# A change to a kernel

A Trainium2 kernel in raw Bass. Each change is traced through the code before it is run; then its result is given, and at the end why.

## The inputs

From the reference program:

~~~python
D_MODEL = 1024
BATCH = 1
SEQ = 512
DEPTH = 1
CHUNK = 64
Q_BLOCK = 128
MEM_LEN = 256
EPS = 1e-6
SSM_WIDTH = D_MODEL
SSM_GROUP = 16
SSM_GROUPS = SSM_WIDTH // SSM_GROUP
SSM_STATE = 64
DT_MIN = 1e-3
DT_MAX = 1e-1
DA_HEADS = 8
DA_HEAD_DIM = D_MODEL // (2 * DA_HEADS)
DA_V_DIM = 2 * DA_HEAD_DIM
DA_QK_WIDTH = DA_HEADS * 2 * DA_HEAD_DIM
DA_WIDTH = DA_HEADS * DA_V_DIM
ROPE_THETA = 10000.0
XA_HEADS = 4
XA_HEAD_DIM = D_MODEL // XA_HEADS
D_FF = 4 * D_MODEL
COL_SSM = SSM_WIDTH
COL_Q = COL_SSM + DA_QK_WIDTH
COL_K = COL_Q + DA_QK_WIDTH
COL_V = COL_K + DA_WIDTH
IN_COLS = COL_V + 2 * D_MODEL
F32 = jnp.float32
DEPTH_2 = 2
N_BRANCH = 4
BRANCH_WIDTH = D_MODEL // N_BRANCH
HEAD_DIM = 64
NSA_HEADS = BRANCH_WIDTH // HEAD_DIM
NSA_CMP_LEN = 32
NSA_CMP_STRIDE = 16
NSA_CMP_HIDDEN = 2 * HEAD_DIM
NSA_SEL_LEN = 64
NSA_N_SEL = 16
NSA_WINDOW = 512
NSA_FORCE_BONUS = 1.0e4
POOL_WINDOWS = (2, 4, 8, 16)
POOL_GROUP = BRANCH_WIDTH // len(POOL_WINDOWS)
CONV_WIDTH = 3
def setup_inputs(seed=0):
    out = dict(first_inputs(seed))
    for name, value in second_inputs(seed + 1).items():
        if name != "x":
            out[name + "_2"] = value
    return out
def setup_inputs(seed=0):
    import zlib
    import numpy as np
    out = dict(_drawn_inputs(seed))
    spreads = {}
    factors = {'b_gate': 8.0,
     'ssm_lambda_re': 64.0,
     'ssm_lambda_im': 26.776,
     'ssm_log_dt': 27.16,
     'ssm_b_re': 38.184,
     'ssm_b_im': 37.8,
     'ssm_c_re': 37.68,
     'ssm_c_im': 37.496,
     'b_glu': 8.0,
     'da_lambda_k2': 2.72,
     'fox_f_bias_2': 34.28,
     'cmp_pos_2': 7.67,
     'cmp_b1_2': 43.005,
     'cmp_b2_2': 25.975,
     'pool_scale_2': 2.956}
    for name, (base, spread) in spreads.items():
        noise = np.random.default_rng([zlib.crc32(name.encode()), seed]).standard_normal(out[name].shape)
        drawn = base * np.exp(spread * noise) if base else spread * noise
        out[name] = __import__('jax').numpy.asarray(drawn.astype(out[name].dtype))
    for name, factor in factors.items():
        out[name] = (out[name] * factor).astype(out[name].dtype)
    return out
~~~

## The kernel

This version passes the check below. Parts that the changes do not touch are left out, as marked.

~~~python
from contextlib import ExitStack
import numpy as np
import concourse.bass as bass
from concourse import mybir
F32 = mybir.dt.float32
F32R = mybir.dt.float32r
ALU = mybir.AluOpType
ACT = mybir.ActivationFunctionType
AX = mybir.AxisListType
P = 128
D = 1024
T = 512
KT = D // P
TT = T // P
MEM = 256
EPS = 1e-6
# ... lines 17 to 22 left out
LO, HI = 16, 32
# ... lines 24 to 26 left out
LAYERS = 2
NH = 4
CMP_LEN, CMP_STRIDE = 32, 16
NC = (T - CMP_LEN) // CMP_STRIDE + 1
NBR = 4
Q_U, Q_HEAD, Q_GB = 0, 2, 10
Q_GLU, Q_DA, Q_SSM, Q_MIX = 12, 14, 16, 18
Q_KX, Q_VX, Q_XQ, Q_XO = 20, 22, 24, 26
Q_FF, Q_L2 = 28, 44
FF_ORDER = ((1, 0), (1, 1), (2, 0), (1, 2), (2, 1), (1, 3), (2, 2), (2, 3))
S_H0, S_YSG, S_YA, S_MEMN, S_YS2, S_MG, S_HX, S_OX, S_HF, S_L2 = (KT * i for i in range(10))
S_H, S_OBR, S_ACC, SL = (KT * i for i in range(4))
QL = 19
Q_END = Q_L2 + LAYERS * QL
V_MIX_PRE, V_BGATE, V_SSMD, V_BGLU, V_MIX_POST = 0, 8, 24, 32, 40
# ... lines 42 to 45 left out
L_NORM, L_POOL, L_CONV, L_FBIAS, L_B1, L_B2K = 0, 8, 10, 16, 17, 19
L_END = 20
C_ID, C_CAUSAL, C_CHUNK, C_SWAP = 0, 128, 256, 384
# ... lines 49 to 54 left out
def build(nc, x_in, mem_in, weights, vecs, lvecs, consts, rope1, rope2, b_pad, c_pad,
          cmp_w1, cmp_pos, cmp_w2k, cmp_w2v, cmp_b2v, pool_w, out):
    ctx = ExitStack()
    with ctx:
# ... lines 59 to 64 left out
        def rounded(name, home, first, n, width=T):
            t = nc.alloc_sbuf_tensor_at(name, [P, n * width], F32R, offset=place[home] + 4 * T * first)
            return t[:, :].rearrange("p (k t) -> p k t", k=n, t=width)
        def sem(name):
            return ctx.enter_context(nc.semaphore(name))
        def sems(name, n):
            return [sem(f"{name}{i}") for i in range(n)]
        def blocks(ap, n, width=T):
            return ap.rearrange("p (k t) -> p k t", k=n, t=width)
        X = blocks(sb("residual", KT * T)[:, :], KT)
# ... lines 75 to 79 left out
        U = blocks(U_[:, :], KT)
        R = sb("wide_region", 32 * T)
        RB = blocks(R[:, :], 32)
        R3 = sb("work_region", 16 * T)
        WB = blocks(R3[:, :], 16)
# ... lines 85 to 90 left out
        LVEC = sb("layer_vectors", L_END)
        CON = sb("constants", C_END)
        SMALL = sb("small", 240)
        ident = CON[:, C_ID:C_ID + P]
        ones = SMALL[:, 0:1]
        VAR, R0, RT, RSTD = SMALL[:, 4:8], SMALL[:, 8:12], SMALL[:, 12:16], SMALL[:, 16:20]
        HALF = SMALL[:, 20:52]
        HVAR, HR0, HRT, HRS = (SMALL[:, 52 + 32 * i:84 + 32 * i] for i in range(4))
        NMAX, RSUM, RINV = SMALL[:, 180:184], SMALL[:, 184:188], SMALL[:, 188:192]
        LAMP, LAME, NLAM, HN08 = SMALL[:, 192:194], SMALL[:, 194:196], SMALL[:, 196:197], SMALL[:, 197:198]
        ONE_ROW = SMALL[0:1, 200:232]
        bank = [ctx.enter_context(nc.psum_tensor(f"bank{i}", [P, T], F32)) for i in range(8)]
        TMP = [WB[:, i, :] for i in range(4)]
        ROT = [[WB[:, 6 + 2 * d + c, :] for c in range(2)] for d in range(2)]
        SS = [[WB[:, 10 + 2 * d + c, :] for c in range(2)] for d in range(2)]
        PTMP = [WB[:, 14 + c, :] for c in range(2)]
# ... lines 107 to 110 left out
        LOT = V_[:, 0:1024].rearrange("p (n c i) -> p n c i", n=PAIRS, c=2)
        HIT = V_[:, 1024:3072].rearrange("p (n c j) -> p n c j", n=PAIRS, c=2)
# ... lines 113 to 117 left out
        W_HEADS = weight_parts("head_weight", "wide_region", 8)
        W_MAIN = weight_parts("weight", "attention_work", 0)
        H1_HI, H1_LO = rounded("h1_hi", "normed", 0, 8), rounded("h1_lo", "residual", 0, 8)
        YSG_HI, YSG_LO = rounded("gelu_hi", "wide_region", 24, 8), rounded("gelu_lo", "work_region", 0, 8)
        YA_HI, YA_LO = rounded("ya_hi", "work_region", 8, 8), rounded("ya_lo", "wide_region", 16, 8)
        MEMN_HI, MEMN_LO = rounded("memn_hi", "normed", 0, KT, MEM), rounded("memn_lo", "normed", 4, KT, MEM)
        YS2_HI, YS2_LO = rounded("ys2_hi", "wide_region", 24, 8), rounded("ys2_lo", "u_region", 0, 8)
        MG_HI, MG_LO = rounded("mg_hi", "v_region", 0, 8), rounded("mg_lo", "work_region", 0, 8)
        HX_HI, HX_LO = rounded("hx_hi", "wide_region", 16, 8), rounded("hx_lo", "wide_region", 8, 8)
        OX_HI, OX_LO = rounded("ox_hi", "v_region", 0, 8), rounded("ox_lo", "normed", 0, 8)
        H_HI, H_LO = rounded("h_hi", "v_region", 0, 8), rounded("h_lo", "normed", 0, 8)
        F_HI = [rounded(f"ff_hi{i}", "wide_region", 16 * i + 8, 8) for i in range(2)]
        F_LO = [rounded(f"ff_lo{i}", "wide_region", 16 * i, 8) for i in range(2)]
        OBR_HI, OBR_LO = rounded("obr_hi", "work_region", 0, 8), rounded("obr_lo", "wide_region", 24, 8)
# ... lines 132 to 137 stand in the diff
        YS2 = U
        PAIR = [EX[:, 8, :], EX[:, 9, :]]
        MG = WB[:, 0:8, :]
# ... lines 141 to 146 stand in the diff
        YF = U
# ... lines 148 to 153 stand in the diff
        G12 = CW[:, 0:64].rearrange("p (t g) -> p t g", t=TT)
        HID, KCR, KC, VC, KCT = CW[:, 64:128], CW[:, 128:128 + NC], CW[:, 160:160 + NC], CW[:, 192:256], CW[:, 256:320]
        RAW, RTMP = RB[:, 8:11, :], RB[:, 11:14, :]
        FZ, FL = RB[:, 14, :], RB[:, 15, :]
# ... lines 158 to 167 left out
        ML = [RB[:, 4 * i:4 * i + 4, :] for i in range(6)] + [WB[:, 8 + 4 * i:12 + 4 * i, :] for i in range(2)]
        w_full, mm_done, evac_done = sems("w_full", 4), sems("mm_done", 4), sems("evac_done", 4)
        x_loaded, consts_in, mem_loaded, rope2_in, out_stored = (
# ... lines 171 to 176 stand in the diff
        rstd_ready, bc_ready, bc_used = sem("rstd_ready"), sem("bc_ready"), sem("bc_used")
        x_ready = sem("x_ready")
        cl_zero, prep_dt, prep_exp, prep_arg, prep_sin, prep_done = (
            sem("cl_zero"), sem("prep_dt"), sem("prep_exp"), sem("prep_arg"), sem("prep_sin"), sem("prep_done"))
        ct_in = sem("ct_in")
        bl_full = sems("bl_full", PPB)
        bu_ready, bu_used, tab_ready, ss_ready = sem("bu_ready"), sem("bu_used"), sem("tab_ready"), sem("ss_ready")
        cl_ready, y_done, y_used = sem("cl_ready"), sem("y_done"), sem("y_used")
# ... lines 185 to 196 left out
        sw_ready, sw_used, nq_ready, f_log, f_ready = (
# ... lines 198 to 206 left out
        def bank_free(pe, quad, s):
            if s >= 2:
                pe.wait_ge(evac_done[s - 2], quad + 1)
            elif not (isinstance(quad, int) and quad == 0):
                pe.wait_ge(evac_done[s + 2], quad)
        def gemm(pe, quad, s, hi, lo, width=T, stage=None, part=range(KT), parts=W_MAIN):
            if part[0] == 0:
                pe.wait_ge(w_lo[s], quad + 1)
                bank_free(pe, quad, s)
            to = bank[s % 2][:, 0:width]
            w_h, w_l = parts[0][s % 2], parts[1][s % 2]
            for k in part:
                if stage is not None:
                    pe.wait_ge(lo_ready, stage + (k + 1))
                pe.matmul(to, w_h[:, k, :], hi[:, k, 0:width], start=(k == 0), stop=False)
                pe.matmul(to, w_h[:, k, :], lo[:, k, 0:width], start=False, stop=False)
# ... lines 223 to 243 stand in the diff
                act.wait_ge(mm_done[s - 2], quad + 1)
            elif not (isinstance(quad, int) and quad == 0):
                act.wait_ge(mm_done[s + 2], quad)
            act.activation(parts[0][s % 2], slot[s], ACT.Copy).then_inc(w_hi[s], 1)
        def weight_lo(eng, quad, s, parts=W_MAIN):
            eng.wait_ge(w_hi[s], quad + 1)
            eng.tensor_tensor(parts[1][s % 2], slot[s], parts[0][s % 2].bitcast(F32),
                              ALU.subtract).then_inc(w_lo[s], 1)
        def ahead(act, quad, s, parts=W_MAIN):
            if s < 2:
                weight_hi(act, quad, s + 2, parts)
            else:
                weight_hi(act, quad + 1, s - 2, parts)
        def round_hi(act, stage, k, hi, t):
            act.wait_ge(t_ready, stage + (k + 1))
            act.activation(hi, t, ACT.Copy).then_inc(hi_ready, 1)
        def rest_lo(dve, stage, k, lo, t, hi):
            dve.wait_ge(hi_ready, stage + (k + 1))
# ... lines 262 to 283 stand in the diff
            pool.drain()
            pool.tensor_tensor(rt, r0, r0, ALU.mult)
# ... lines 286 to 291 left out
        def norm_root(pool, n, tiles=TT):
# ... lines 293 to 297 left out
        def norm_spread(pe, n, tiles=TT):
# ... lines 299 to 305 left out
        def norm_apply(dve, n, dst, src, gain, width=T):
            dve.wait_ge(bc_ready, n + 1)
            for k in range(KT):
                op = dve.scalar_tensor_tensor(dst[:, k, 0:width], src[:, k, 0:width], gain[:, k:k + 1],
                                              bank[7][:, 0:width], ALU.mult, ALU.mult)
            op.then_inc(bc_used, 1)
            return op
        def norm_split(dve, n, stage, t, hi, lo, src, gain, width=T):
            dve.wait_ge(bc_ready, n + 1)
            for k in range(KT + 2):
                if k < KT:
                    dve.scalar_tensor_tensor(t[:, k, 0:width], src[:, k, 0:width], gain[:, k:k + 1],
                                             bank[7][:, 0:width], ALU.mult, ALU.mult).then_inc(t_ready, 1)
                if k >= 2:
# ... lines 320 to 330 stand in the diff
        def one(ap, i):
            if isinstance(i, int):
# ... lines 333 to 351 left out
        def _(sp):
            for s in range(4):
                sp.dma_start(slot[s], weights[s]).then_inc(w_full[s], 16)
            with sp.Fori(1, Q_END) as quad:
                for s in range(4):
                    src = sp.snap(quad * 4 + s)
# ... lines 358 to 364 left out
        def _(pe):
# ... lines 366 to 368 left out
            for c in range(2):
                mm = pe.matmul(bank[5][:, c:c + 1], LAMP[:, c:c + 1].to_broadcast([P, P]), ones, start=True, stop=True)
            mm.then_inc(lam_sum, 1)
# ... lines 372 to 381 stand in the diff
            def da_score(b, j, c):
                m = 8 * b + 2 * j + c
# ... lines 384 to 421 left out
            def head_body(b, last):
                for q in range(PPB):
                    da_score(b, q, 0)
# ... lines 425 to 432 stand in the diff
                    if q < PPB - 1:
                        s5_in(b, q + 1)
                    elif not last:
                        s5_in(b + 1, 0)
                    if q:
                        da_turn(b, q - 1)
# ... lines 439 to 444 stand in the diff
            heads(pe, head_body)
            for s in (2, 3):
                gemm(pe, Q_GB, s, H1_HI, H1_LO)
# ... lines 448 to 461 left out
            for s in range(4):
# ... lines 463 to 470 left out
                gemm(pe, Q_GLU, s, YSG_HI, YSG_LO, T, S_YSG if s == 0 else None)
            for s in range(4):
# ... lines 473 to 490 stand in the diff
                pe.wait_ge(evac_done[s], Q_XQ + 2)
            def xa_score(i):
                h, j = divmod(i, TT)
# ... lines 494 to 517 left out
            for i in range(XH * TT + 2):
                if i < XH * TT:
                    xa_score(i)
                if 1 <= i <= XH * TT:
# ... lines 522 to 529 stand in the diff
            for step, (which, c) in enumerate(FF_ORDER):
                hi, lo = (H_HI, H_LO) if which == 1 else (F_HI[c % 2], F_LO[c % 2])
                if which == 1 and c == 0:
# ... lines 533 to 564 stand in the diff
                for i in range(3):
# ... lines 566 to 579 stand in the diff
                    rows = slice(64 * c, 64 * c + 64)
                    for l in range(CMP_LEN):
# ... lines 582 to 668 left out
                for ob in range(KT):
                    s, quad = ob % 4, q0 + (15 + ob // 4)
                    pe.wait_ge(w_lo[s], quad + 1)
                    bank_free(pe, quad, s)
                    w_h, w_l = W_MAIN[0][s % 2], W_MAIN[1][s % 2]
                    for i in range(NBR):
                        for k in (2 * i, 2 * i + 1):
                            to = bank[4 * (ob % 2) + i][:, :]
                            pe.matmul(to, w_h[:, k, :], OBR_HI[:, k, :], start=(k == 2 * i), stop=False)
                            pe.matmul(to, w_h[:, k, :], OBR_LO[:, k, :], start=False, stop=False)
# ... lines 679 to 686 stand in the diff
            act.dma_start(X, x_in).then_inc(x_loaded, 16)
            act.dma_start(VEC[:, :], vecs).then_inc(consts_in, 16)
            act.dma_start(CON[:, :], consts).then_inc(consts_in, 16)
            act.dma_start(TAB[:, :], rope1).then_inc(consts_in, 16)
            act.sem_inc(da_exp, 1)
            act.sem_inc(da_copied, 1)
            act.sem_inc(da_out, 1)
            act.sem_inc(at_exp, 2)
# ... lines 695 to 715 left out
            def gate_b(blk):
                s = blk % 4
                act.wait_ge(mm_done[s], Q_GB + blk // 4 + 1)
                act.activation(RB[:, 8 + blk, :], bank[s % 2][:, :], ACT.Identity,
                               bias=column(V_BGATE + 8 + blk)).then_inc(evac_done[s], 1)
            def head_evac(hd, s):
# ... lines 722 to 724 left out
                if s < 2:
                    raw, swapped = ((QRAW, QSW), (KRAW, KSW))[s]
                    scale = DH ** -0.5 if s == 0 else 1.0
                    if not isinstance(hd, int):
                        act.wait_ge(rope_done, hd)
                    for quarter in range(4):
                        other = quarter ^ 1
                        act.activation(swapped[32 * quarter:32 * quarter + 32, :],
                                       bank[s][32 * other:32 * other + 32, :], ACT.Copy, scale=scale)
                    act.activation(raw, bank[s][:, :], ACT.Copy, scale=scale).then_inc(evac_done[s], 1)
                elif s == 2:
# ... lines 736 to 745 stand in the diff
            def da_exponent(b, j, c):
                act.wait_ge(da_max, 8 * b + 2 * j + c + 1)
                at = 2 * (j % 2) + c
                act.activation(PR[c][:, 0:(j + 1) * P], bank[5][:, 0:(j + 1) * P], ACT.Exp,
                               bias=NMAX[:, at:at + 1], accum_out=RSUM[:, at:at + 1]).then_inc(da_exp, 1)
# ... lines 751 to 754 left out
            def head_body(b, last):
                for q in range(PPB):
                    act.wait_ge(y_done, 4 * b + q + 1)
                    act.activation(CL[q][:, :, 32 * q:32 * q + 32],
                                   CT[:, 4 * b + q, :, :] if isinstance(b, int) else
                                   CT[:, bass.ds(4 * b + q, 1), :, :].rearrange("p a c m -> p (a c) m"),
                                   ACT.Copy).then_inc(cl_ready, 1)
                    da_exponent(b, q, 0)
                    if last and q % 2:
                        gate_b(q // 2)
# ... lines 765 to 771 stand in the diff
                da_copy(b, 3)
                act.wait_ge(da_pv, 4 * b + 6)
                act.activation(one(YA, b), bank[7][:, :], ACT.Copy).then_inc(da_out, 1)
                if not last:
                    head_evac(b + 1, 3)
            act.sem_inc(da_turned, 1)
# ... lines 778 to 801 left out
            for blk in range(KT):
# ... lines 803 to 813 left out
                act.activation(PAIR[blk % 2], bank[s % 2][:, :], ACT.Sigmoid,
                               bias=column(V_BGLU + blk)).then_inc(evac_done[s], 1)
                if blk >= 4:
                    act.activation(R[:, 4 * s * T:4 * (s + 1) * T], R[:, 4 * s * T:4 * (s + 1) * T],
                                   ACT.Sigmoid).then_inc(gates_done, 1)
            for k in range(KT):
                round_hi(act, S_YS2, k, YS2_HI[:, k, :], YS2[:, k, :])
            for blk in range(KT):
                ahead(act, Q_DA + blk // 4, blk % 4)
            for blk in range(KT + 1):
                if blk < KT:
# ... lines 825 to 851 stand in the diff
                ahead(act, Q_XQ + blk // 4, blk % 4)
                copy_out(act, Q_XQ + blk // 4, blk % 4, QX[:, blk, :], XD ** -0.5)
            def xa_exponent(i):
# ... lines 855 to 857 left out
                at = i % 2
# ... lines 859 to 869 left out
            act.sem_inc(t_ready, KT)
            for i in range(XH * TT + 3):
                if i < XH * TT:
                    xa_exponent(i)
                if 1 <= i <= XH * TT:
                    xa_copy(i - 1)
                if i >= 3 and (i - 3) % TT == TT - 1:
# ... lines 877 to 887 stand in the diff
                ahead(act, quad, s)
                act.wait_ge(ff_lo, 4 * i + (KT * c + s + 1))
                act.wait_ge(mm_done[s], quad + 1)
                act.activation(RELU[s % 2], bank[s % 2][:, :], ACT.Relu).then_inc(evac_done[s], 1)
                act.drain()
                act.activation(one(F_HI[c % 2], 4 * i + s), RELU[s % 2], ACT.Square).then_inc(ff_hi, 1)
            for step, (which, c) in enumerate(FF_ORDER[:-1]):
                with act.Fori(0, 2) as i:
                    for s in range(4):
                        if which == 1:
                            ff_block(c, i + (Q_FF + 2 * step), i, s)
                        else:
                            ahead(act, i + (Q_FF + 2 * step), s)
            act.wait_ge(ms_ready, 6)
            for blk in range(KT):
                s, quad = blk % 4, Q_L2 - 2 + blk // 4
# ... lines 904 to 919 stand in the diff
                def store(quad, s, dst, scale=1.0):
                    ahead(act, quad, s)
                    copy_out(act, quad, s, dst, scale)
                store(q0, 0, RAW[:, 0, :], 64 ** -0.5)
# ... lines 924 to 950 stand in the diff
                            op = act.activation(HID[:, 32 * c:32 * c + NC], bank[6 + c][:, 32 * c:32 * c + NC], ACT.Silu,
                                                bias=LVEC[:, L_B1 + c:L_B1 + c + 1])
# ... lines 953 to 955 left out
                act.activation(KCR, bank[6][:, 64:64 + NC], ACT.Identity,
                               bias=LVEC[:, L_B2K:L_B2K + 1]).then_inc(kcr_ready, 1)
# ... lines 958 to 962 left out
                def exponent(i):
                    h, j, kind = STEPS[i]
                    width = NC if kind == "cmp" else (j + 1) * P
                    act.wait_ge(at_max, L * NS + (i + 1))
                    act.wait_ge(at_turned, L * NS + (i + 1))
                    at = i % 2
# ... lines 969 to 998 left out
                for n in range(FILL, 40):
# ... lines 1000 to 1006 left out
                    if m >= 2:
                        group = ML[m - 2]
                        act.activation(group, group, ACT.Sigmoid).then_inc(sig_ready, 1)
                for ob in range(KT + 1):
                    if ob < KT:
# ... lines 1012 to 1021 stand in the diff
            dve.memset(HALF, -0.5)
            dve.memset(ONE_ROW, 1.0)
            dve.drain()
            dve.sem_inc(bu_used, 1)
            dve.sem_inc(ss_ready, 2)
            dve.sem_inc(y_used, 1)
            dve.sem_inc(ff_lo, 2)
# ... lines 1029 to 1192 left out
            for blk in range(KT + 1):
                if blk < KT:
                    s = blk % 4
                    dve.wait_ge(mm_done[s], Q_SSM + blk // 4 + 1)
                    dve.tensor_tensor(PAIR[blk % 2], RB[:, blk, :], bank[s % 2][:, :], ALU.mult).then_inc(evac_done[s], 1)
                    dve.drain()
                    dve.tensor_tensor(MG[:, blk, :], MG[:, blk, :], PAIR[blk % 2], ALU.add).then_inc(t_ready, 1)
                if blk:
                    rest_lo(dve, S_MG, blk - 1, MG_LO[:, blk - 1, :], MG[:, blk - 1, :], MG_HI[:, blk - 1, :])
            norm_mean(dve, 2)
            dve.wait_ge(x_again, 16)
            residual_add(dve, 2, YB, vec(V_MIX_POST))
            norm_mean(dve, 3)
            norm_split(dve, 3, S_HX, HX, HX_HI, HX_LO, X, vec(V_X_PRE))
            def xa_rest(h):
                for e in range(2):
                    rest_lo(dve, S_OX, 2 * h + e, OX_LO[:, 2 * h + e, :], bank[6 + e][:, :], OX_HI[:, 2 * h + e, :])
            for i in range(XH * TT + 1):
                if i >= 7 and (i - 7) % TT == 0:
                    xa_rest((i - 7) // TT)
                if i < XH * TT:
                    at = i % 2
# ... lines 1215 to 1217 left out
                if i:
                    at = (i - 1) % 2
                    dve.wait_ge(xa_exp, i)
                    dve.reciprocal(RINV[:, at:at + 1], RSUM[:, at:at + 1])
                    dve.drain()
                    dve.tensor_scalar(APR[at][:, 0:MEM], APR[at][:, 0:MEM], RINV[:, at:at + 1], None,
                                      ALU.mult).then_inc(xa_probs, 1)
            xa_rest(XH - 1)
            norm_mean(dve, 4)
            residual_add(dve, 4, YB, vec(V_X_POST))
            norm_mean(dve, 5)
            norm_split(dve, 5, S_HF, H, H_HI, H_LO, X, vec(V_FF_PRE))
            for step, (which, c) in enumerate(FF_ORDER):
                with dve.Fori(0, 2) as i:
# ... lines 1232 to 1251 left out
            with dve.Fori(0, LAYERS) as L:
# ... lines 1253 to 1377 left out
                for ob in range(KT + 1):
                    if ob < KT:
# ... lines 1380 to 1393 left out
                        dve.tensor_tensor(ACC[:, ob, :], ml[:, 0, :], ml[:, 1, :], ALU.add).then_inc(t_ready, 1)
                    if ob:
                        rest_lo(dve, stages + S_ACC, ob - 1, ACC_LO[:, ob - 1, :], ACC[:, ob - 1, :], ACC_HI[:, ob - 1, :])
                for blk in range(KT):
                    s = blk % 4
                    dve.wait_ge(mm_done[s], q0 + (18 + blk // 4))
# ... lines 1400 to 1406 stand in the diff
        def _(pool):
            pool.dma_start(CT, c_pad).then_inc(ct_in, 16)
# ... lines 1409 to 1525 left out
            with pool.Fori(0, LAYERS) as L:
                q0 = pool.snap(QL * L + Q_L2)
                for s in range(2):
# ... lines 1529 to 1535 stand in the diff
                pool.dma_start(R[:, 24 * T:32 * T], layer(cmp_w1)).then_inc(w1_in, 16)
                norm_root(pool, L + 7)
# ... lines 1538 to 1548 left out
        return (np.arange(T, dtype=f)[None, :] * inv[:, None]).astype(f)
# ... lines 1550 to 1574 left out
    for blk in range(2):
# ... lines 1576 to 1604 left out
    parts = [u_blk, per_head, gb, stream(npa(w_glu)[0]), stream(npa(w_da_proj)[0]),
             stream(npa(w_ssm_proj)[0]), stream(npa(w_mix_out)[0]), wkv, stream(npa(w_xq)[0]),
             stream(npa(w_xo)[0])] + ff
# ... lines 1608 to 1683 left out
~~~

## The check

Each version is built for the chip and then run in the instruction-level simulator with its race detector on. The run must end, and the outputs must be finite and agree with the reference within bounds. A version can fail by a data race, a semaphore race, a deadlock, NaN or inf, wrong values, a read of memory that it has not written, or a refusal by the build. The simulator fills memory that was never written with NaN and refuses most reads of bytes that still belong to an earlier tile.

## Change 1, to the kernel above

~~~diff
--- before.py
+++ after.py
@@ -132,6 +132,7 @@
         ACC_HI, ACC_LO = rounded("acc_hi", "v_region", 0, 8), rounded("acc_lo", "u_region", 0, 8)
         QRAW, QSW, KRAW, KSW, QH, KH, VH = (EX[:, i, :] for i in range(7))
         PR = [EX[:, 7, :], EX[:, 8, :]]
+        VT_H = WB[:, 5, :]
         PC = WB[:, 4, :]
         PTB = [EX[:, 9, :], EX[:, 10, :]]
         YA = RB[:, 16:24, :]
@@ -141,6 +142,7 @@
         SQ = WB[:, 8:16, :]
         MEMRAW, MEMN = blocks(V_[:, 2048:4096], KT, MEM), blocks(H_[:, 2048:4096], KT, MEM)
         MSQ = blocks(V_[:, 0:2048], KT, MEM)
+        VT_X = [RB[:, 24, :], RB[:, 25, :]]
         KX, VX = blocks(U_[:, 0:2048], KT, MEM), blocks(U_[:, 2048:4096], 2, D)
         YB = RB[:, 0:8, :]
         HX, QX = RB[:, 8:16, :], RB[:, 24:32, :]
@@ -148,6 +150,7 @@
         RELU = [EX[:, 8 + i, :] for i in range(3)]
         APR, APT = [EX[:, 8, :], EX[:, 9, :]], [EX[:, 10, :], WB[:, 15, :]]
         NQ, KS, KW, VSW = WB[:, 0:2, :], WB[:, 2, :], WB[:, 3, :], WB[:, 4, :]
+        VT = [RB[:, 6, :], RB[:, 7, :]]
         FQ, FK, FV = WB[:, 5:7, :], WB[:, 7:9, :], WB[:, 9:11, :]
         FCQ, FCK, KCVC = WB[:, 11, :], WB[:, 12, :], WB[:, 13, :]
         CW = R3[:, 14 * T:15 * T]
@@ -171,6 +174,8 @@
             sem("x_loaded"), sem("consts_in"), sem("mem_loaded"), sem("rope2_in"), sem("out_stored"))
         x_again = sem("x_again")
         const_ready = sem("const_ready")
+        hv_ready, hv_turned, v_turned, v_used, g_turned = (
+            sem("hv_ready"), sem("hv_turned"), sem("v_turned"), sem("v_used"), sem("g_turned"))
         w_hi, w_lo = sems("w_hi", 4), sems("w_lo", 4)
         t_ready, hi_ready, lo_ready = sem("t_ready"), sem("hi_ready"), sem("lo_ready")
         sq_ready, ms_ready, var_ready = sem("sq_ready"), sem("ms_ready"), sem("var_ready")
@@ -223,21 +228,19 @@
                 mm = pe.matmul(to, w_l[:, k, :], hi[:, k, 0:width], start=False, stop=(k == KT - 1))
             if part[-1] == KT - 1:
                 mm.then_inc(mm_done[s], 1)
-        def gemm_tokens(pe, quad, s, hi, lo, tiles=TT, parts=W_MAIN):
-            w_h, w_l = parts[0][s % 2], parts[1][s % 2]
-            pe.wait_ge(w_lo[s], quad + 1)
-            bank_free(pe, quad, s)
+        def turn_values(pe, quad, s, n, src, to, tiles=TT):
+            pe.wait_ge(evac_done[s], quad + 1)
             for t in range(tiles):
-                to, at = bank[s % 2][:, t * P:(t + 1) * P], slice(t * P, (t + 1) * P)
-                for k in range(KT):
-                    pe.matmul(to, hi[:, k, at], w_h[:, k, :], start=(k == 0), stop=False)
-                    pe.matmul(to, hi[:, k, at], w_l[:, k, :], start=False, stop=False)
-                    mm = pe.matmul(to, lo[:, k, at], w_h[:, k, :], start=False, stop=(k == KT - 1))
-            mm.then_inc(mm_done[s], 1)
-        def both(pe, quad, hi, lo, stage, width=T):
+                mm = pe.transpose(to[:, t * P:(t + 1) * P], src[:, t * P:(t + 1) * P], ident)
+            mm.then_inc(v_turned, 1)
+        def both(pe, quad, hi, lo, stage, width=T, norm=None):
             for i in range(2):
                 for s in range(4):
                     gemm(pe, quad + i, s, hi, lo, width, stage if i == 0 and s == 0 else None)
+                    if norm is not None and 4 * i + s:
+                        norm_sum_block(pe, norm, 4 * i + s - 1)
+            if norm is not None:
+                norm_sum_block(pe, norm, KT - 1)
         def weight_hi(act, quad, s, parts=W_MAIN):
             act.wait_ge(w_full[s], 16 * quad + 16)
             if s >= 2:
@@ -262,22 +265,31 @@
             dve.tensor_tensor(lo, t, hi.bitcast(F32), ALU.subtract).then_inc(lo_ready, 1)
         def squares(act, src, width=T, to=SQ):
             for k in range(KT):
-                op = act.activation(to[:, k, 0:width], src[:, k, 0:width], ACT.Square)
-            op.then_inc(sq_ready, 1)
+                act.activation(to[:, k, 0:width], src[:, k, 0:width], ACT.Square).then_inc(sq_ready, 1)
+        def squares_of_sum(act, adds):
+            for k in range(KT):
+                act.wait_ge(x_ready, KT * (adds - 1) + (k + 1))
+                act.activation(SQ[:, k, :], X[:, k, :], ACT.Square).then_inc(sq_ready, 1)
+        def norm_sum_block(pe, n, k, tiles=TT, squared=SQ):
+            if k == 0 and not (isinstance(n, int) and n == 0):
+                pe.wait_ge(var_ready, n)
+            pe.wait_ge(sq_ready, n * KT + (k + 1))
+            for t in range(tiles):
+                mm = pe.matmul(bank[6][:, t * KT + k:t * KT + k + 1], squared[:, k, t * P:(t + 1) * P], ones,
+                               start=True, stop=True)
+            if k == KT - 1:
+                mm.then_inc(ms_ready, 1)
         def norm_sums(pe, n, tiles=TT, squared=SQ):
-            pe.wait_ge(sq_ready, n + 1)
-            if not (isinstance(n, int) and n == 0):
-                pe.wait_ge(var_ready, n)
-            for t in range(tiles):
-                for k in range(KT):
-                    mm = pe.matmul(bank[6][:, t:t + 1], squared[:, k, t * P:(t + 1) * P], ones,
-                                   start=(k == 0), stop=(k == KT - 1))
-            mm.then_inc(ms_ready, 1)
+            for k in range(KT):
+                norm_sum_block(pe, n, k, tiles, squared)
         def norm_mean(dve, n, tiles=TT):
             dve.wait_ge(ms_ready, n + 1)
             if not (isinstance(n, int) and n == 0):
                 dve.wait_ge(rstd_ready, n)
-            dve.tensor_scalar(VAR[:, 0:tiles], bank[6][:, 0:tiles], 1.0 / D, EPS, ALU.mult,
+            dve.tensor_reduce(VAR[:, 0:tiles], bank[6][:, 0:tiles * KT].rearrange("p (t k) -> p t k", t=tiles),
+                              AX.X, ALU.add)
+            dve.drain()
+            dve.tensor_scalar(VAR[:, 0:tiles], VAR[:, 0:tiles], 1.0 / D, EPS, ALU.mult,
                               ALU.add).then_inc(var_ready, 1)
         def root(pool, v, r0, rt, rs):
             pool.tensor_tensor(r0, v, HALF[:, 0:v.shape[-1]], ALU.pow)
@@ -320,11 +332,16 @@
                     rest_lo(dve, stage, k - 2, lo[:, k - 2, :], t[:, k - 2, :], hi[:, k - 2, :])
             dve.sem_inc(bc_used, 1)
         def residual_add(dve, n, y, gain):
-            norm_apply(dve, n, y, y, gain)
-            dve.drain()
-            for k in range(KT):
-                op = dve.tensor_tensor(X[:, k, :], X[:, k, :], y[:, k, :], ALU.add)
-            op.then_inc(x_ready, 1)
+            dve.wait_ge(bc_ready, n + 1)
+            for k in range(KT + 1):
+                if k < KT:
+                    op = dve.scalar_tensor_tensor(y[:, k, :], y[:, k, :], gain[:, k:k + 1], bank[7][:, :],
+                                                  ALU.mult, ALU.mult)
+                if k == KT - 1:
+                    op.then_inc(bc_used, 1)
+                if k:
+                    dve.tensor_tensor(X[:, k - 1, :], X[:, k - 1, :], y[:, k - 1, :], ALU.add).then_inc(x_ready, 1)
+                dve.drain()
         def copy_out(act, quad, s, dst, scale=1.0):
             act.wait_ge(mm_done[s], quad + 1)
             act.activation(dst, bank[s % 2][:, 0:dst.shape[-1]], ACT.Copy, scale=scale).then_inc(evac_done[s], 1)
@@ -372,10 +389,13 @@
             norm_spread(pe, 0)
             for quad in range(Q_U, Q_HEAD + 1):
                 for s in range(4):
-                    if quad == Q_HEAD and s == 3:
-                        gemm_tokens(pe, quad, s, H1_HI, H1_LO, TT, W_HEADS)
-                    else:
-                        gemm(pe, quad, s, H1_HI, H1_LO, T, S_H0 if quad == 0 and s == 0 else None, parts=W_HEADS)
+                    gemm(pe, quad, s, H1_HI, H1_LO, T, S_H0 if quad == 0 and s == 0 else None, parts=W_HEADS)
+            def head_values(hd, src=VT_H):
+                pe.wait_ge(hv_ready, hd + 1)
+                for t in range(TT):
+                    mm = pe.transpose(bank[1][:, t * P:(t + 1) * P], src[:, t * P:(t + 1) * P], ident)
+                mm.then_inc(hv_turned, 1)
+            head_values(0, PR[0])
             for s in range(4):
                 pe.wait_ge(evac_done[s], 2)
             pe.wait_ge(prep_done, 1)
@@ -425,8 +445,6 @@
                     if last:
                         if q % 2:
                             gemm(pe, Q_GB, q // 2, H1_HI, H1_LO, parts=W_HEADS)
-                    elif q == 3:
-                        gemm_tokens(pe, b + (Q_HEAD + 1), q, H1_HI, H1_LO, TT, W_HEADS)
                     else:
                         gemm(pe, b + (Q_HEAD + 1), q, H1_HI, H1_LO, parts=W_HEADS)
                     da_score(b, q, 1)
@@ -439,6 +457,8 @@
                         s5_out(b, q - 1)
                         da_values(b, q - 1)
                 da_turn(b, 3)
+                if not last:
+                    head_values(b + 1)
                 s5_out(b, 3)
                 da_values(b, 3)
             s5_in(0, 0)
@@ -473,18 +493,22 @@
                 gemm(pe, Q_GLU + 1, s, YSG_HI, YSG_LO)
             both(pe, Q_DA, YA_HI, YA_LO, S_YA)
             both(pe, Q_SSM, YS2_HI, YS2_LO, S_YS2)
-            both(pe, Q_MIX, MG_HI, MG_LO, S_MG)
-            norm_sums(pe, 2)
+            both(pe, Q_MIX, MG_HI, MG_LO, S_MG, norm=2)
             for s in range(4):
                 gemm(pe, Q_KX, s, MEMN_HI, MEMN_LO, MEM)
             norm_spread(pe, 2)
             for s in range(4):
                 gemm(pe, Q_KX + 1, s, MEMN_HI, MEMN_LO, MEM)
-            for s in range(4):
-                gemm_tokens(pe, Q_VX, s, MEMN_HI, MEMN_LO, 2)
-            norm_sums(pe, 3)
-            for s in range(4):
-                gemm_tokens(pe, Q_VX + 1, s, MEMN_HI, MEMN_LO, 2)
+            for n in range(KT + 1):
+                if n == 4:
+                    norm_sums(pe, 3)
+                if n < KT:
+                    gemm(pe, Q_VX + n // 4, n % 4, MEMN_HI, MEMN_LO, MEM)
+                if n:
+                    if n > 2:
+                        pe.wait_ge(v_used, n - 2)
+                    turn_values(pe, Q_VX + (n - 1) // 4, (n - 1) % 4, n - 1, VT_X[(n - 1) % 2],
+                                bank[2 + (n - 1) % 2], 2)
             norm_spread(pe, 3)
             both(pe, Q_XQ, HX_HI, HX_LO, S_HX)
             for s in range(4):
@@ -522,8 +546,7 @@
                     xa_turn(i - 1)
                 if i >= 2:
                     xa_values(i - 2)
-            both(pe, Q_XO, OX_HI, OX_LO, S_OX)
-            norm_sums(pe, 4)
+            both(pe, Q_XO, OX_HI, OX_LO, S_OX, norm=4)
             norm_spread(pe, 4)
             norm_sums(pe, 5)
             norm_spread(pe, 5)
@@ -533,32 +556,28 @@
                     pe.wait_ge(lo_ready, S_HF + KT)
                 if which == 2:
                     pe.wait_ge(ff_lo, KT * (c + 1) + 2)
-                with pe.Fori(0, 2) as i:
-                    for s in range(4):
-                        gemm(pe, i + (Q_FF + 2 * step), s, hi, lo)
-            norm_sums(pe, 6)
+                if step < len(FF_ORDER) - 1:
+                    with pe.Fori(0, 2) as i:
+                        for s in range(4):
+                            gemm(pe, i + (Q_FF + 2 * step), s, hi, lo)
+                else:
+                    both(pe, Q_FF + 2 * step, hi, lo, None, norm=6)
             norm_spread(pe, 6)
+            norm_sums(pe, 7)
             with pe.Fori(0, LAYERS) as L:
                 q0 = pe.snap(QL * L + Q_L2)
-                norm_sums(pe, L + 7)
                 norm_spread(pe, L + 7)
                 for s in range(4):
                     gemm(pe, q0, s, H_HI, H_LO, T, SL * L + (S_L2 + S_H) if s == 0 else None)
-                gemm_tokens(pe, q0 + 1, 0, H_HI, H_LO)
+                gemm(pe, q0 + 1, 0, H_HI, H_LO)
                 pe.wait_ge(w_lo[1], q0 + 2)
                 bank_free(pe, q0 + 1, 1)
                 (w_h, w_l) = W_MAIN[0][1], W_MAIN[1][1]
                 terms = ((w_h, H_HI), (w_h, H_LO), (w_l, H_HI))
                 for k in range(KT):
                     for n, (w, h) in enumerate(terms):
-                        pe.matmul(bank[1][:, :], w[:, k, :], h[:, k, :], start=(k == 0 and n == 0),
-                                  stop=(k == KT - 1 and n == 2))
-                for t in range(TT):
-                    for k in range(KT):
-                        for n, (w, h) in enumerate(terms):
-                            mm = pe.matmul(bank[4][:, 16 * t:16 * t + 12], h[:, k, t * P:(t + 1) * P],
-                                           w[:, k, 2:14], start=(k == 0 and n == 0),
-                                           stop=(k == KT - 1 and n == 2))
+                        mm = pe.matmul(bank[1][:, :], w[:, k, :], h[:, k, :], start=(k == 0 and n == 0),
+                                       stop=(k == KT - 1 and n == 2))
                 mm.then_inc(mm_done[1], 1)
                 for s in (0, 1, 2):
                     pe.wait_ge(evac_done[s], q0 + 1)
@@ -566,14 +585,23 @@
                     mm = pe.matmul(bank[(2, 3, 5)[i]][:, :], CON[:, C_SWAP:C_SWAP + P], RAW[:, i, :],
                                    start=True, stop=True)
                 mm.then_inc(sw_ready, 1)
-                for s in (2, 3):
-                    gemm(pe, q0 + 1, s, H_HI, H_LO)
-                for s in (0, 1):
+                turn_values(pe, q0 + 1, 0, L * 3 + KT, VT[0], bank[6])
+                gemm(pe, q0 + 1, 2, H_HI, H_LO)
+                pe.wait_ge(evac_done[1], q0 + 2)
+                for t in range(TT):
+                    mm = pe.transpose(bank[4][:, t * P:(t + 1) * P], FZ[:, t * P:(t + 1) * P], ident)
+                mm.then_inc(g_turned, 1)
+                gemm(pe, q0 + 1, 3, H_HI, H_LO)
+                for s in range(4):
                     gemm(pe, q0 + 2, s, H_HI, H_LO)
-                for s in (2, 3):
-                    gemm_tokens(pe, q0 + 2, s, H_HI, H_LO)
+                    if s == 3:
+                        turn_values(pe, q0 + 2, 2, L * 3 + (KT + 1), VT[1], bank[7])
                 for s in range(4):
                     gemm(pe, q0 + 3, s, H_HI, H_LO)
+                    if s == 0:
+                        pe.wait_ge(v_used, L * 3 + (KT + 1))
+                        turn_values(pe, q0 + 2, 3, L * 3 + (KT + 2), VT[0], bank[6])
+                pe.wait_ge(v_used, L * 3 + (KT + 3))
                 pe.wait_ge(flat_ready, L + 1)
                 pe.wait_ge(w1_in, 16 * L + 16)
                 for c in range(2):
@@ -679,8 +707,7 @@
                             mm = pe.matmul(to, w_l[:, k, :], OBR_HI[:, k, :], start=False,
                                            stop=(k == 2 * i + 1))
                     mm.then_inc(mm_done[s], 1)
-                both(pe, q0 + 17, ACC_HI, ACC_LO, SL * L + (S_L2 + S_ACC))
-            norm_sums(pe, 9)
+                both(pe, q0 + 17, ACC_HI, ACC_LO, SL * L + (S_L2 + S_ACC), norm=L + 8)
             norm_spread(pe, 9)
         @block.scalar
         def _(act):
@@ -736,10 +763,15 @@
                     act.activation(one(RB, hd), bank[0][:, :], ACT.Identity,
                                    bias=column(hd + V_BGATE)).then_inc(evac_done[s], 1)
                 else:
+                    act.wait_ge(hv_turned, hd + 1)
                     act.activation(VH, bank[1][:, :], ACT.Copy).then_inc(evac_done[s], 1)
+            def head_values(hd, dst=VT_H):
+                ahead(act, hd + Q_HEAD, 3, W_HEADS)
+                act.wait_ge(mm_done[3], hd + (Q_HEAD + 1))
+                act.activation(dst, bank[1][:, :], ACT.Copy).then_inc(hv_ready, 1)
             for s in range(4):
                 if s == 3:
-                    ahead(act, Q_HEAD, s, W_HEADS)
+                    head_values(0, PR[0])
                 head_evac(0, s)
             act.wait_ge(prep_done, 1)
             act.wait_ge(cl_zero, 1)
@@ -765,7 +797,7 @@
                     if not last and q < 3:
                         head_evac(b + 1, q)
                     if not last and q == 3:
-                        ahead(act, b + (Q_HEAD + 1), q, W_HEADS)
+                        head_values(b + 1)
                     da_exponent(b, q, 1)
                     if q:
                         da_copy(b, q - 1)
@@ -825,27 +857,30 @@
                     ahead(act, Q_SSM + blk // 4, blk % 4)
                 if blk:
                     round_hi(act, S_MG, blk - 1, MG_HI[:, blk - 1, :], MG[:, blk - 1, :])
+            def store_values(n, src, dst):
+                act.wait_ge(v_turned, n + 1)
+                act.activation(dst, src, ACT.Copy).then_inc(v_used, 1)
             def store_and_square(quad, s, blk):
                 ahead(act, quad, s)
                 act.wait_ge(mm_done[s], quad + 1)
-                act.activation(YB[:, blk, :], bank[s % 2][:, :], ACT.Copy)
-                act.activation(SQ[:, blk, :], bank[s % 2][:, :], ACT.Square).then_inc(evac_done[s], 1)
+                act.activation(SQ[:, blk, :], bank[s % 2][:, :], ACT.Square).then_inc(sq_ready, 1)
+                act.activation(YB[:, blk, :], bank[s % 2][:, :], ACT.Copy).then_inc(evac_done[s], 1)
             for blk in range(KT):
                 store_and_square(Q_MIX + blk // 4, blk % 4, blk)
-            act.drain()
-            act.sem_inc(sq_ready, 1)
             for blk in range(KT):
                 ahead(act, Q_KX + blk // 4, blk % 4)
                 copy_out(act, Q_KX + blk // 4, blk % 4, KX[:, blk, :])
-            for blk in range(KT):
-                if blk == 4:
-                    act.wait_ge(x_ready, 1)
-                    squares(act, X)
-                s = blk % 4
-                ahead(act, Q_VX + blk // 4, s)
-                act.wait_ge(mm_done[s], Q_VX + blk // 4 + 1)
-                act.activation(VX[:, :, blk * P:(blk + 1) * P],
-                               bank[s % 2][:, 0:2 * P].rearrange("p (t n) -> p t n", t=2), ACT.Copy).then_inc(evac_done[s], 1)
+            for n in range(KT + 1):
+                if n == 4:
+                    squares_of_sum(act, 1)
+                if n < KT:
+                    if n >= 2:
+                        act.wait_ge(v_turned, n - 1)
+                    ahead(act, Q_VX + n // 4, n % 4)
+                    copy_out(act, Q_VX + n // 4, n % 4, VT_X[n % 2][:, 0:MEM])
+                if n:
+                    store_values(n - 1, bank[2 + (n - 1) % 2][:, 0:2 * P].rearrange("p (t n) -> p t n", t=2),
+                                 VX[:, :, (n - 1) * P:n * P])
             for k in range(KT):
                 round_hi(act, S_HX, k, HX_HI[:, k, :], HX[:, k, :])
             for blk in range(KT):
@@ -877,11 +912,8 @@
                     xa_round((i - 3) // TT)
             for blk in range(KT):
                 store_and_square(Q_XO + blk // 4, blk % 4, blk)
-            act.drain()
-            act.sem_inc(sq_ready, 1)
-            act.wait_ge(x_ready, 2)
             act.wait_ge(ms_ready, 5)
-            squares(act, X)
+            squares_of_sum(act, 2)
             for k in range(KT):
                 round_hi(act, S_HF, k, H_HI[:, k, :], H[:, k, :])
             def ff_block(c, quad, i, s):
@@ -904,16 +936,14 @@
                 if blk < KT - 2:
                     ahead(act, quad, s)
                 act.wait_ge(evac_done[s], quad + 1)
-                op = act.activation(SQ[:, blk, :], YF[:, blk, :], ACT.Square)
-            op.then_inc(sq_ready, 1)
+                act.activation(SQ[:, blk, :], YF[:, blk, :], ACT.Square).then_inc(sq_ready, 1)
+            act.wait_ge(ms_ready, 7)
+            squares_of_sum(act, 3)
             with act.Fori(0, LAYERS) as L:
                 q0 = act.snap(QL * L + Q_L2)
                 stages = act.snap(SL * L + S_L2)
                 weight_hi(act, q0, 0)
                 weight_hi(act, q0, 1)
-                act.wait_ge(x_ready, L + 3)
-                act.wait_ge(ms_ready, L + 7)
-                squares(act, X)
                 act.wait_ge(lvec_in, 16 * L + 16)
                 for k in range(KT):
                     round_hi(act, stages + S_H, k, H_HI[:, k, :], H[:, k, :])
@@ -924,27 +954,33 @@
                 store(q0, 1, RAW[:, 1, :], 64 ** -0.5)
                 store(q0, 2, RAW[:, 2, :])
                 store(q0, 3, KCVC)
-                store(q0 + 1, 0, VSW)
+                store(q0 + 1, 0, VT[0])
                 ahead(act, q0 + 1, 1)
                 act.wait_ge(mm_done[1], q0 + 2)
-                act.activation(FZ, bank[1][:, :], ACT.Identity, bias=LVEC[:, L_FBIAS:L_FBIAS + 1])
-                act.activation(G12[:, :, 0:12], bank[4][:, 0:64].rearrange("p (t g) -> p t g", t=TT)[:, :, 0:12],
-                               ACT.Sigmoid).then_inc(evac_done[1], 1)
+                act.activation(FZ, bank[1][:, :], ACT.Identity,
+                               bias=LVEC[:, L_FBIAS:L_FBIAS + 1]).then_inc(evac_done[1], 1)
                 act.drain()
                 act.activation(FL, FZ, ACT.Abs)
                 act.drain()
                 act.activation(FL, FL, ACT.Exp, scale=-1.0)
                 act.drain()
-                act.activation(FL, FL, ACT.Ln, bias=1.0).then_inc(f_log, 1)
+                act.activation(FL, FL, ACT.Ln, bias=1.0)
+                store_values(L * 3 + KT, bank[6][:, :], VSW)
                 store(q0 + 1, 2, FQ[:, 0, :], 64 ** -0.5)
+                act.wait_ge(g_turned, L + 1)
+                act.activation(G12[:, :, 0:12], bank[4][:, :].rearrange("p (t g) -> p t g", t=TT)[:, :, 2:14],
+                               ACT.Sigmoid).then_inc(f_log, 1)
                 store(q0 + 1, 3, FQ[:, 1, :], 64 ** -0.5)
                 store(q0 + 2, 0, FK[:, 0, :])
                 store(q0 + 2, 1, FK[:, 1, :])
-                store(q0 + 2, 2, FV[:, 0, :])
-                store(q0 + 2, 3, FV[:, 1, :])
+                store(q0 + 2, 2, VT[1])
+                store(q0 + 2, 3, VT[0])
+                store_values(L * 3 + (KT + 1), bank[7][:, :], FV[:, 0, :])
                 for i in range(2):
                     for s in range(4):
                         store(q0 + (3 + i), s, RB[:, 4 * i + s, :])
+                        if i == 0 and s == 0:
+                            store_values(L * 3 + (KT + 2), bank[6][:, :], FV[:, 1, :])
                     if i == 0:
                         act.wait_ge(hid_mm, L + 1)
                         for c in range(2):
@@ -1012,10 +1048,13 @@
                         ahead(act, q0 + (15 + ob // 4), ob % 4)
                     if ob:
                         round_hi(act, stages + S_ACC, ob - 1, ACC_HI[:, ob - 1, :], ACC[:, ob - 1, :])
-                for blk in range(KT - 2):
-                    ahead(act, q0 + (17 + blk // 4), blk % 4)
-            act.wait_ge(x_ready, 3 + LAYERS)
-            squares(act, X)
+                act.wait_ge(ms_ready, L + 8)
+                for blk in range(KT):
+                    s, quad = blk % 4, q0 + (17 + blk // 4)
+                    if blk < KT - 2:
+                        ahead(act, quad, s)
+                    act.wait_ge(evac_done[s], quad + 1)
+                    act.activation(SQ[:, blk, :], X[:, blk, :], ACT.Square).then_inc(sq_ready, 1)
         @block.vector
         def _(dve):
             dve.memset(SMALL[:, 0:4], 1.0)
@@ -1400,7 +1439,7 @@
                     op = dve.tensor_tensor(X[:, blk, :], X[:, blk, :], bank[s % 2][:, :], ALU.add)
                     op.then_inc(evac_done[s], 1)
                 dve.drain()
-                dve.sem_inc(x_ready, 1)
+                dve.sem_inc(x_ready, KT)
             norm_mean(dve, 9)
             norm_apply(dve, 9, H, X, vec(V_FINAL))
         @block.gpsimd
@@ -1529,7 +1568,7 @@
                     weight_lo(pool, q0, s)
                 def layer(ap):
                     return ap[bass.ds(L, 1)].rearrange("a p n -> (a p) n")
-                pool.wait_ge(x_ready, L + 3)
+                pool.wait_ge(x_ready, L * KT + 3 * KT)
                 pool.dma_start(LVEC[:, :], layer(lvecs)).then_inc(lvec_in, 16)
                 for dst, src in ((W2K, cmp_w2k), (W2V, cmp_w2v), (B2V, cmp_b2v), (POS, cmp_pos), (LW[:, 288:544], pool_w)):
                     pool.dma_start(dst, layer(src)).then_inc(lw_in, 16)
~~~

### Trace

1. The hunks, in order.
- New views: VT_H (`WB[:, 5, :]`), VT_X (RB 24, 25), VT (RB 6, 7). New semaphores: hv_ready, hv_turned, v_turned, v_used, g_turned.
- `gemm_tokens` gives way to `gemm` plus a PE transpose (`turn_values`). `both` gains interleaved norm sums.
- `squares`, `squares_of_sum`, `norm_sum_block`: sq_ready counts 8 per norm, and bank 6 gets 32 columns. `norm_mean` reduces, drains, then scales.
- `residual_add` is pipelined, with x_ready 8 per call.
- PE and ACT heads use `head_values` with PR[0] or VT_H and bank 1.
- Memory values go through VT_X and banks 2, 3.
- `store_and_square` writes SQ first (sq_ready) and YB second (evac_done); the drain and sem_inc after both loops are removed.
- Layer loop: values through VT and banks 6, 7; gates through FZ and bank 4; norm L+8 is interleaved. The pool wait becomes `L * KT + 3 * KT`.

2. Do the heads keep bank 1 ordered? For head b+1, the PE gemm with s=3 fills bank 1, ACT waits mm_done[3], copies to VT_H and increments hv_ready. PE transposes back into bank 1 and increments hv_turned. `head_evac(b + 1, 3)` waits `hv_turned, hd + 1`, copies VH and increments evac_done[3]. The next writer of bank 1 is gemm s=1, which waits evac_done[3]. Head 0 uses PR[0]; its first `da_exponent` overwrite follows the hv_turned wait. PE reaches gemm q=3 before `da_score(b, 3, 1)`, so ACT at `head_values(b + 1)` is fed. No cycle appears.

3. Norm sums: each column t*8+k is one matmul with start and stop, so no accumulation group is left open across columns. The Trainium skill's PSUM page says start clears bits, not data, so earlier columns survive. `norm_mean` reads 32 columns shaped (4, 8) and reduces over k. With tiles=2 it reads 16 columns. The overwrite of bank 6 by norm n waits `var_ready, n`, an increment placed on an instruction after the reduce and its drain.

4. Memory values. n=0: gemm 0 and copy to VT_X[0]. n=1: gemm 1, then turn 0 into bank 2. At n=2 ACT waits v_turned >= 1 before rewriting VT_X[0]. At n=3 PE waits v_used >= 1 before turning value 2 into bank 2. At n=8 it waits v_used >= 6 before turning value 7 into bank 3, last used by value 5. At n=4 PE runs `norm_sums(pe, 3)` while ACT, having stored value 2, runs `squares_of_sum(act, 1)` on x_ready 1..8. Those counts come from DVE after `norm_spread(pe, 2)`, already issued. The transpose puts tokens on partitions and features on columns, as VX needs.

5. Does removing the drain and `act.sem_inc(sq_ready, 1)` uncover YB? The new order is `act.activation(SQ[:, blk, :], ..., ACT.Square).then_inc(sq_ready, 1)` followed by `act.activation(YB[:, blk, :], ..., ACT.Copy).then_inc(evac_done[s], 1)`. The sq_ready increment for block 7 therefore precedes the write of YB[7]. First use, norm 2: sq_ready reaches 24 with SQ[7]. PE then runs four Q_KX gemms before `norm_spread(pe, 2)`. The gemm for s=1 calls bank_free, which waits `evac_done[3], Q_KX` = 22. The eighth Q_MIX block has quad 19, s=3; its increment brings evac_done[3] to 20, and 22 counts one more for each of quads 20 and 21.

6. That count needs correcting. Q_KX is quad 20, s=1, so the wait is `evac_done[3] >= 20`, exactly the increment on YB[7]. The spread comes after it, so bc_ready covers YB[7] and norm 2 is ordered.

7. Second use, norm 4. PE runs `both(pe, Q_XO, OX_HI, OX_LO, S_OX, norm=4)` and immediately `norm_spread(pe, 4)`. The last gemm is quad 27, s=3, whose bank_free waits evac_done[1] >= 28, block 5. After it come sum block 6 and sum block 7, the latter waiting sq_ready >= 40, met by SQ[7]. Then ms_ready 5, DVE `norm_mean(dve, 4)`, var_ready 5, pool root, rstd_ready, spread, bc_ready 5. No printed wait in this chain names evac_done[3] >= 28.

8. Who reads YB[7] then? `residual_add(dve, 4, YB, ...)` waits only `bc_ready, n + 1`. At k=7 it reads and rewrites y[:, 7, :] in place. The ACT write of YB[7] comes after the last increment that DVE transitively observes. YB[6] precedes SQ[7] in the FIFO ACT queue and is covered; YB[7] is not.

9. Can another path close it? The bodies of `norm_root` and `norm_spread` are partly left out and untouched; both are general in n. A later ACT increment seen by pool cannot serve: after YB[7], ACT waits `ms_ready, 5`, then `squares_of_sum(act, 2)` waits x_ready >= 9, which comes from this same residual_add. The next `ahead` is later still. A wait on it before norm_root 4 would be a cycle. Only evac_done[3] itself could order the pair, and the first printed PE wait on it is in the FF gemms, after `norm_spread(pe, 5)`. The old code had `act.drain()` and a sem_inc after both writes, which covered all of YB.

10. The same gap touches PSUM: ACT reads bank 1 for YB[7], but PE next writes bank 1 in the FF phase behind bank_free. That part is closed.

11. Layer loop. VT[0] is turned into bank 6 (v_turned 3L+9) and stored to VSW; `store(q0 + 2, 3, VT[0])` follows that store. PE waits `v_used, L * 3 + (KT + 1)` before bank 6 is rewritten. VT[1] goes to bank 7, whose norm readers finished before H_LO was complete. The later RB[6] and RB[7] stores follow the third `store_values`. G12 takes columns 2:14 of the transposed FZ, now with the LVEC bias added; the bias rows are in left-out lines. f_log moves after g_turned, so a later DVE touch of FZ is ordered.

12. Norm L+8: ACT waits `ms_ready, L + 8`, then evac_done from DVE's X add, then squares. Sums for 7, 8, 9 pair with the spreads. x_ready is 24 before the loop and rises by 8 per layer, matching the pool wait.

13. Most places hold. The fault is YB[7] at norm 4: an ACT write and a DVE read and write with nothing between them. On time the write would usually land first, so values would look right, but the race detector should object. The forecast is a data race, with residual doubt for the unseen helper lines.

Verdict before the run: it fails with a data race (chance of passing: 14 in 100).

### Result

The version failed with a data race.

~~~text
RaceCondition: Single-core race (core 0)
READ(wide_region_53) without proper synchronization with prior op WRITE(wide_region_53) which is Activation instruction #591, but this READ is only synchronized with Activation instructions through #590.
Prior Instruction I-8489 : ACT Activation out=[dt.float32@wide_region_53_set+3584:[[16384, 128], [1, 512]]] in=[dt.float32@bank1_set:[[512, 128], [1, 512]], 0, 1, 0] func=ActivationFunctionType.Copy  update:S[evac_done3]++1
Current Instruction I-11166 : DVE TensorScalarPtr out=[dt.float32@wide_region_53_set+3584:[[16384, 128], [1, 512]]] in=[dt.float32@wide_region_53_set+3584:[[16384, 128], [1, 512]], dt.float32@vectors_58_set+71:[[197, 128], [1, 1]], dt.float32@bank7_set:[[512, 128], [1, 512]]] op0=AluOpType.mult reverse0=False op1=AluOpType.mult reverse1=False apply_transpose=False is_tensor_scalar_addr=False is_scalar_tensor_tensor=True is_tensor_tensor_scan=False negate_second_output=False  update:S[bc_used]++1
~~~

## Trying a fix

Steps 7 and 8 found this: the WRITE is YB[7]'s Copy, Activation #591 with evac_done3, the READ is the bc_used operation of residual_add 4, and #590, the Square with sq_ready, is the last Activation instruction covered. A repair must put evac_done[3] >= 28 before bc_ready 5.

~~~diff
--- before.py
+++ after.py
@@ -548,4 +548,5 @@
                     xa_values(i - 2)
             both(pe, Q_XO, OX_HI, OX_LO, S_OX, norm=4)
+            pe.wait_ge(evac_done[3], Q_XO + 2)
             norm_spread(pe, 4)
             norm_sums(pe, 5)
~~~

The last Q_XO block has quad 27, so its YB copy brings evac_done[3] to 28, which is Q_XO + 2. PE now waits for that before the spread that feeds residual_add. The copy depends only on a finished matmul, so no cycle arises. Norm 2 gets the same order from bank_free; norms 6, 8 and 9 take their data from DVE. What remains is a hidden fault in the layer loop, such as the gate bias rows or bank reuse. Chance of passing: 82 in 100.

The patched version passed the check.

The run confirms that the added PE wait closes the race and that no second fault shows in the simulator; the patched version was not run on a chip. The patch cures the fault: `pe.wait_ge(evac_done[3], Q_XO + 2)` puts YB[7] before the spread that `residual_add` waits for. It gives up only PE's freedom to pass this point before that copy; the split `sq_ready` counts and the interleaved sums stay. The try says that a repair must put evac_done[3] >= 28 before bc_ready 5, which is too strict: the write of YB[7] only has to come before DVE's read of it at k = 7, so a DVE wait for `evac_done[3]` >= 28 before that read would also order the pair.

## Why change 1 failed

The deciding rule is that an increment on a compute instruction covers that instruction and the earlier compute instructions on ACT's queue, not the next one. It rests on the message and on the Trainium skill's PSUM page, which calls the ScalarE queue strict FIFO. Before the change, `act.drain()` and `act.sem_inc(sq_ready, 1)` followed both writes.

The Trainium skill's overview calls unsynchronised access to the same memory a real hazard. Here the Copy has a long chain of work in which to finish, so actual damage on a chip is unclear and was not run.

The trace in hindsight. The forecast before change 1 was right. Steps 7 and 8 decided it, and the patched version's pass bears them out.

Step 5 is false in "waits `evac_done[3], Q_KX` = 22": `Q_KX` is 20, as step 6 corrects, and this orders norm 2.

Step 9 is false in "Only evac_done[3] itself could order the pair". The square of X[0] follows YB[7] on ACT and raises `sq_ready` to 41 once `x_ready` is 9, which the add signals at k = 1. DVE simply has no printed wait on it before k = 7.

Steps 9 and 11 rest partly on left-out lines. The first result settles the doubt over the hidden helper lines for norm 4, and the pass of the patched version leaves no sign of a fault in the layer loop of step 11.

To carry over. When one semaphore increment after a batch is split into one per instruction, check for each buffer whether its last write comes before or after the increment that its reader's chain ends on. Repeat the check at every call site, since an unrelated wait may cover one and not another.
